# A change to a kernel

A Trainium2 kernel in Tile. Each change is traced through the code before it is run; then its result is given, and at the end why.

## The inputs

From the reference program:

~~~python
D_MODEL = 1024
BATCH = 1
SEQ = 256
DEPTH = 1
CHUNK = 64
GLA_HEADS = 4
GLA_DK = 64
GLA_DV = 128
GLA_GATE_RANK = 16
GLA_TAU = 16.0
ATT_HEADS = 8
ATT_DH = 64
IDX_HEADS = 8
IDX_DH = 32
TOPK_MAX = 256
Q_BLOCK = CHUNK
REL_BUCKETS = 32
REL_MAX_DIST = 128
N_GROUPS = 4
EXPERTS_PER_GROUP = 8
N_EXPERTS = N_GROUPS * EXPERTS_PER_GROUP
EXPERT_TOPK = 2
D_EXPERT = 128
EPS = 1e-6
GLA_QK_W = GLA_HEADS * GLA_DK
GLA_V_W = GLA_HEADS * GLA_DV
ATT_W = ATT_HEADS * ATT_DH
IDX_Q_W = IDX_HEADS * IDX_DH
SPLITS = (GLA_QK_W, GLA_QK_W, GLA_V_W, GLA_V_W, GLA_GATE_RANK, ATT_W, ATT_W, ATT_W, IDX_Q_W, IDX_DH, IDX_HEADS, D_MODEL, D_MODEL)
D_IN = 2 * GLA_QK_W + 2 * GLA_V_W + GLA_GATE_RANK + 3 * ATT_W + IDX_Q_W + IDX_DH + IDX_HEADS + 2 * D_MODEL
DEPTH_2 = 2
N_A_LAYERS = DEPTH_2 // 2
N_B_LAYERS = DEPTH_2 - N_A_LAYERS
D_FF = 2816
D_RNN = 1344
N_LRU_BLOCKS = 16
LRU_BLOCK = D_RNN // N_LRU_BLOCKS
CONV_WIDTH = 4
LRU_C = 8.0
N_HEADS = 16
HEAD_DIM = 64
Q_BLOCK_2 = 128
def setup_inputs(seed=0):
    out = dict(first_inputs(seed))
    for name, value in second_inputs(seed + 1).items():
        if name != "x":
            out[name + "_2"] = value
    return out
def setup_inputs(seed=0):
    import zlib
    import numpy as np
    out = dict(_drawn_inputs(seed))
    spreads = {}
    factors = {'g_gla': 4.161,
     'g_q': 8.0,
     'g_k': 8.0,
     'b_re': 8.0,
     'rg_b_a_2': 21.656,
     'rg_b_x_2': 8.0,
     'rel_bias': 3.267,
     'b_rg': 6.391,
     'ffn1_post_g_2': 2.727,
     'ffn2_post_g_2': 3.395,
     'kv_norm_g_2': 2.914}
    for name, (base, spread) in spreads.items():
        noise = np.random.default_rng([zlib.crc32(name.encode()), seed]).standard_normal(out[name].shape)
        drawn = base * np.exp(spread * noise) if base else spread * noise
        out[name] = jnp.asarray(drawn.astype(out[name].dtype))
    for name, factor in factors.items():
        out[name] = (out[name] * factor).astype(out[name].dtype)
    return out
~~~

## The kernel

This version passes the check below. Parts that the changes do not touch are left out, as marked.

~~~python
import math
from contextlib import ExitStack
import numpy as np
import concourse.bass as bass
import concourse.tile as tile
from concourse import mybir
F32 = mybir.dt.float32
FR = mybir.dt.float32r
I32 = mybir.dt.int32
ALU = mybir.AluOpType
AF = mybir.ActivationFunctionType
AX = mybir.AxisListType
PSUM = bass.MemoryType.PSUM
D = 1024
# ... lines 15 to 17 left out
RNN = 1344
RT = 11
RP = RT * 128
BLK = 84
FA = (2, 2)
OVF = (2, 0)
FB = (3, 0, 1, 0)
TAIL = {('ffn1', 0): 4, ('ffn2', 0): 4, ('ffn1', 1): 3, ('ffn2', 1): 4}
EPS = 1e-6
NEG = -1.0e30
FILL = -3.0e38
MARK = -3.3e38
PAIRS = [(m, k) for m in range(RT) for k in range(RT)
# ... lines 31 to 37 left out
def _rows(w, r0, nk):
    return w[r0:r0 + 128 * nk].reshape(nk, 128, -1).transpose(1, 0, 2).reshape(128, -1)
def _rows4(w, c0):
    return w.reshape(4, 128, 1024)[:, :, c0:c0 + 512].transpose(1, 0, 2).reshape(128, -1)
def _bucket():
# ... lines 43 to 45 left out
    large = 8 + (np.log(nf / np.float32(8)) / np.float32(math.log(16)) * np.float32(8)).astype(np.int32)
    large = np.minimum(large, 15)
    return np.where(rel > 0, 16, 0) + np.where(n < 8, n, large)
def constants():
    p = np.arange(128)[:, None]
    c = np.arange(128)[None, :]
    parts = [
# ... lines 53 to 64 left out
    cst = np.ascontiguousarray(np.concatenate([np.asarray(a, np.float32) for a in parts], 1))
    oh = np.ascontiguousarray((np.arange(32)[:, None] == _bucket()[None, :]).astype(np.float32))
    return cst, oh, np.eye(128, dtype=np.float32)
C_ID, C_LT, C_TS, C_TI, C_CI, C_CA, C_AD, C_IO, C_ON, C_W4, C_W8, C_GO = (
# ... lines 69 to 71 left out
def pack(i):
# ... lines 73 to 97 left out
    def ffn(n, l):
        g, u, d = (i[f'{n}_w_{s}_2'][l] for s in ('gate', 'up', 'down'))
        for j in range(NJ):
            ch.append(_cols(g, 256 * j))
            ch.append(_cols(u, 256 * j))
            if 2 <= j < NJ + 2 - TAIL[n, l]:
                ch.append(_rows(d, 256 * (j - 2), 2))
        for j in range(NJ - TAIL[n, l], NJ):
            ch.append(_rows(d, 256 * j, 2))
    ffn('ffn1', 0)
    rw = i['rg_w_in_2'][0]
    pad = z(1024, RP - RNN)
    rg = np.concatenate([rw[:, RNN:], pad, rw[:, :RNN], pad], 1)
    for j in range(6):
        ch.append(_cols(rg, 256 * j))
    lw = z(4, 128, 16, 128)
    n = 0
    wa, wx = i['rg_w_a_2'][0], i['rg_w_x_2'][0]
    for m, k in PAIRS:
        for s, ww in enumerate((wa, wx)):
# ... lines 118 to 121 left out
                m0, m1 = max(lo, m * 128), min(hi, m * 128 + 128)
                if k0 < k1 and m0 < m1:
                    t[k0 - k * 128:k1 - k * 128, m0 - m * 128:m1 - m * 128] = ww[b, k0 - lo:k1 - lo, m0 - lo:m1 - lo]
            lw[n // 16, :, n % 16] = t
            n += 1
    ch += [lw[j].reshape(128, 2048) for j in range(4)]
    for j in range(6, 11):
        ch.append(_cols(rg, 256 * j))
    ro = np.concatenate([i['rg_w_out_2'][0], z(1536 - RNN, 1024)], 0)
    for j in range(6):
        ch.append(_rows(ro, 256 * j, 2))
    ffn('ffn2', 0)
    kv = i['w_kv_2']
    for j in (4, 5, 6, 7, 0, 1, 2, 3):
        ch.append(_cols(kv, 256 * j))
    ffn('ffn1', 1)
# ... lines 138 to 141 left out
    ffn('ffn2', 1)
    cst, oh, idn = constants()
    def rt(v):
        v = v.reshape(-1, RNN)
        v = np.concatenate([v, z(v.shape[0], RP - RNN)], 1)
        return v.reshape(-1, RT, 128).transpose(2, 0, 1).reshape(128, -1)
# ... lines 148 to 151 left out
    out = {
        'ws': np.stack(ch),
        'cst': cst, 'oh': oh, 'idn': idn,
# ... lines 155 to 160 left out
        'x': i['x'].reshape(T, D),
    }
    return {k: np.ascontiguousarray(v) for k, v in out.items()}
def build(tc, A, out, dbg=None, stop=None, lookback=(5, 8, 8)):
    nc = tc.nc
    dbg = dbg or (lambda name, ap: None)
    with ExitStack() as ctx:
        _build(tc, nc, A, out, dbg, stop, lookback, ctx)
def _build(tc, nc, A, out, dbg, stop, wbufs, ctx):
    E = ctx.enter_context
    V, S, G, PE = nc.vector, nc.scalar, nc.gpsimd, nc.tensor
    cp = E(tc.tile_pool(name="cp", bufs=1))
    mm = E(tc.tile_pool(name="mm", bufs=2, space=PSUM))
    wr = E(tc.tile_pool(name="wr", bufs=wbufs[0]))
    wh = E(tc.tile_pool(name="wh", bufs=wbufs[1]))
    wl = E(tc.tile_pool(name="wl", bufs=wbufs[2]))
    sm = E(tc.tile_pool(name="sm", bufs=4))
    tp = E(tc.tile_pool(name="tp", bufs=3))
    gp = E(tc.tile_pool(name="gp", bufs=2))
    xp = E(tc.tile_pool(name="xp", bufs=1))
    dr = E(tc.tile_pool(name="dr", bufs=1, space=bass.MemoryType.DRAM))
    def pm(tag="A"):
        return mm.tile([128, 512], F32, name="ps" + tag)
    def wide(tag):
        return [pm(tag), pm(tag)]
    def half(tag="half"):
        return tp.tile([128, 512], F32, name=tag, bufs={"half": 3, "hA": 4, "hC": 4}[tag])
    def accs2():
        return [[pm("C"), pm("C")], [pm("D"), pm("D")]]
# ... lines 190 to 192 left out
    class Chunk:
        def __init__(self, nk, eng="AVAV", pool=None):
            src = A['ws'][ci[0]]
            ci[0] += 1
            self.per = nk // 2
            self.t = []
            for q in range(2):
                hi = (pool or wh).tile([128, 1024], FR, name="hi")
                lo = (pool or wl).tile([128, 1024], FR, name="lo")
                rq = wr.tile([128, 1024], F32, name="raw")
                nc.sync.dma_start(rq, src[:, q * 1024:q * 1024 + 1024])
                if eng[2 * q] == "A":
                    S.copy(hi, rq)
                else:
                    V.tensor_copy(hi, rq)
                (V if eng[2 * q + 1] == "V" else G).tensor_tensor(lo, rq, hi.bitcast(F32), op=ALU.subtract)
                self.t.append(tuple(z.rearrange("p (k n) -> p k n", k=self.per) for z in (hi, lo)))
        def at(self, k, c0, n):
            return tuple(z[:, k % self.per, c0:c0 + n] for z in self.t[k // self.per])
    class Plain:
        def __init__(self, hi, lo):
            self.t = (hi, lo)
        def at(self, k, c0, n):
            return tuple(z[:, k, c0:c0 + n] for z in self.t)
    def split(hi, lo, src):
        S.copy(hi, src)
        V.tensor_tensor(lo, src, hi.bitcast(F32), op=ALU.subtract)
# ... lines 220 to 230 left out
    def ix(w, *s):
        return tuple(q[s] for q in w)
    h = cp.tile([128, 2, D], F32, name="h")
    xr = A['x'].rearrange("(a p) d -> p a d", p=128)
    idt = cp.tile([128, 128], F32, name="idt")
    nc.sync.dma_start(h[:, 0], xr[:, 0])
    cst = cp.tile([128, A['cst'].shape[1]], F32, name="cst")
    mhalf = cp.tile([128, 8], F32, name="mhalf")
    V.memset(mhalf, -0.5)
    S.activation(sm.tile([128, 8], F32, name="m8"), mhalf, AF.Square)
    flip = cst[:, C_ID:C_ID + 128]
    ones = cst[:, C_ON:C_ON + 128]
    def gain(name):
        t = gp.tile([128, D], F32, name="g")
        nc.sync.dma_start(t, bcast_rows(A['bg'][BG.index(name):BG.index(name) + 1], D))
        return t
    def rsq(y, v, n):
        G.tensor_tensor(y, v, mhalf[:, 0:n], op=ALU.pow)
    def rstd(parts, mul=1.0, meanwhile=lambda j: None):
        ss = sm.tile([128, 2], F32, name="ss")
        v = sm.tile([128, 1], F32, name="v")
# ... lines 252 to 262 stand in the diff
    def transpose_split(src, dst, tt, k0, ptag="B"):
        p = pm(ptag)
# ... lines 265 to 267 left out
        s = (slice(None), slice(k0, k0 + 4), slice(tt * 128, tt * 128 + 128))
# ... lines 269 to 271 left out
    def pre_a(tt, gb, r=None):
        parts = []
        for hf in range(2):
            s = slice(hf * 512, hf * 512 + 512)
            o = half()
            V.tensor_tensor(o, h[:, tt, s], gb[:, s], op=ALU.mult)
            parts.append(o)
        r = r or hnorm(tt)
        V.tensor_scalar(parts[0], parts[0], r, None, op0=ALU.mult)
        S.activation(parts[1], parts[1], AF.Copy, scale=r)
        return parts, r
    def pre_b(tt, parts, dst, ptag="B"):
        for hf in range(2):
            transpose_split(parts[hf], dst, tt, hf * 4, ptag)
    def pre(tt, gb, dst):
        pre_b(tt, pre_a(tt, gb)[0], dst)
    def newx(n="x"):
        return xp.tile([128, 8, T], FR, name=n + "h"), xp.tile([128, 8, T], FR, name=n + "l")
    def ws(o, W, c0, x, nk=8):
        for k in range(nk):
            mm3(o, W.at(k, c0, 128), ix(x, slice(None), k), k == 0, k == nk - 1)
    def ts(o, x, tt, W, c0, n, nk=8):
        for k0 in range(0, nk, 4):
            for a, b in ((0, 0), (0, 1), (1, 0)):
                for k in range(k0, k0 + 4):
                    mmf(o, x[a][:, k, tt * 128:tt * 128 + 128], W.at(k, c0, n)[b], a + b + k == 0,
                        a == 1 and k == nk - 1)
    def kchunk(eng="AVAV"):
        return Chunk(8, eng)
    def attend_a(qT_, kT_, g4, qt, bias, op, add=None):
        nk = 128 * (qt + 1)
        ps = [pm("A").rearrange("p (a k) -> p a k", a=2) for _ in range(2)]
        for a in range(2):
            for pq in range(2):
                r0 = 64 * pq
                mmf(ps[pq][:, a, 0:nk], qT_[r0:r0 + 64, g4 * 2 + a, qt * 128:qt * 128 + 128],
                    kT_[r0:r0 + 64, g4 * 2 + a, 0:nk])
        out = []
        for pq in range(2):
            lg = half(("hA", "hC")[pq]).rearrange("p (a k) -> p a k", a=2)[:, :, 0:nk]
            mx = sm.tile([128, 2], F32, name="mx2")
            sr = sm.tile([128, 2], F32, name="sr2")
            for a in range(2):
                V.tensor_tensor_reduce(out=lg[:, a], in0=ps[pq][:, a, 0:nk], in1=bias(pq, a), scale=1.0, scalar=FILL,
                                       op0=op, op1=ALU.max, accum_out=mx[:, a:a + 1])
            if add is None:
                V.tensor_scalar(mx, mx, -1.0, None, op0=ALU.mult)
            else:
                V.tensor_tensor(mx, mx, add(pq), op=ALU.add)
                V.scalar_tensor_tensor(mx, mx, -1.0, add(pq), op0=ALU.mult, op1=ALU.add)
# ... lines 322 to 328 left out
    def attend_b(lgs, v, g4, qt, out_split, eye, tag="C"):
# ... lines 330 to 340 left out
        for a in range(2):
            for kt in range(qt + 1):
                for pq in range(2):
                    hh = g4 * 4 + 2 * a + pq
                    r0 = 64 * pq
# ... lines 346 to 354 left out
    gb = gain('g_mix')
    nc.sync.dma_start(idt, A['idn'])
    X = newx()
# ... lines 358 to 364 left out
    with ExitStack() as fctx:
# ... lines 366 to 381 left out
        def add_ts(nj, tag, done, eng="AVAP"):
# ... lines 383 to 486 left out
        for tt in range(2):
# ... lines 488 to 491 left out
        S.activation(e, e, AF.Exp, scale=-1.0)
        S.activation(e, e, AF.Ln, bias=ones[:, 0:1])
        V.scalar_tensor_tensor(ls, pz, 0.0, e, op0=ALU.min, op1=ALU.subtract)
        fill()
        wiT = []
        for tt in range(2):
# ... lines 498 to 511 left out
        for tt in range(2):
# ... lines 513 to 517 left out
        S.activation(e2, ps, AF.Exp, scale=1.0 / 16)
        S.activation(dec.rearrange("p a c -> p (a c)"), pd[:, 0:8], AF.Exp, scale=1.0 / 16)
        V.tensor_tensor(ka, kaps[0], e2, op=ALU.mult)
        mb, mneg = [], []
        for qt in range(2):
            nk = 128 * (qt + 1)
            sc = ft.tile([128, 256], F32, name="q", bufs=4)[:, 0:nk]
            for hp in range(4):
                p = pm("AB"[hp % 2]).rearrange("p (a k) -> p a k", a=2)
                for a in range(2):
                    hh = hp + 4 * a
                    r0 = 32 * hp
# ... lines 530 to 552 left out
        for c in (0, 2, 1, 3):
            r0 = 64 * (c % 2)
# ... lines 555 to 575 left out
        of = []
# ... lines 577 to 592 left out
        for tt in range(2):
# ... lines 594 to 624 left out
        def biases(qt, g4):
            nk = 128 * (qt + 1)
            bts = []
            for pq in range(2):
# ... lines 629 to 631 left out
                G.tensor_tensor(bt, bt, mb[qt].rearrange("p (o k) -> p o k", o=1).to_broadcast([128, 2, nk]),
                                op=ALU.add)
                bts.append(bt)
            return bts
        def at_a(i):
            bts = biases(*order[i])
            lgs[i] = attend_a(qT, kT, order[i][1], order[i][0], lambda pq, a: bts[pq][:, a], ALU.add)
# ... lines 639 to 653 left out
        def mixed(s, p):
            t, x0, x1 = flat(gbt, s), flat(mx[0], s), flat(mx[1], s)
            V.scalar_tensor_tensor(t, t, 1.0, p, op0=ALU.add, op1=ALU.mult)
            V.tensor_tensor(t, t, flat(prod, s), op=ALU.add)
            S.activation(x0, t, AF.Copy, scale=0.5)
            V.scalar_tensor_tensor(x1, t, 0.5, x0.bitcast(F32), op0=ALU.mult, op1=ALU.subtract)
# ... lines 660 to 665 left out
    with ExitStack() as mctx:
        ME = mctx.enter_context
        mp = ME(tc.tile_pool(name="mp", bufs=1))
        mt = ME(tc.tile_pool(name="mt", bufs=2))
        gb = gain('g_ffn')
        xs = (mp.tile([128, 2, D], FR, name="xsh"), mp.tile([128, 2, D], FR, name="xsl"))
        oh = mp.tile([128, 2, 4], F32, name="oh")
        wi = mp.tile([128, 2, 8], F32, name="wi")
        po = accs2()
        WO = [Chunk(2) for _ in range(4)]
        def w_out(tt, k0, k1):
            for nh in range(2):
                for k in range(k0, k1):
                    mm3(po[tt][nh], ix(mx, slice(None), k, slice(tt * 128, tt * 128 + 128)),
                        WO[k // 2].at(k % 2, nh * 512, 512), k == 0, k == 7)
                if k1 == 8:
                    s = slice(nh * 512, nh * 512 + 512)
                    V.tensor_tensor(h[:, tt, s], po[tt][nh], h[:, tt, s], op=ALU.add)
        def first_max(v, n, w0, o, mval):
            q = mt.tile([128, 8], F32, name="fq")
            qm = sm.tile([128, 1], F32, name="fm")
# ... lines 687 to 693 stand in the diff
            parts, turned = [], []
# ... lines 695 to 708 stand in the diff
            for k in range(8):
                mmf(p[:, 0:36], turned[k // 4][:, (k % 4) * 128:(k % 4) * 128 + 128], wrt[:, k], k == 0, k == 7)
# ... lines 711 to 723 stand in the diff
            V.tensor_scalar(ng, gm, -1.0, None, op0=ALU.mult)
            ex = mt.tile([128, 4], F32, name="ex")
            S.activation(ex, L[:, 0:4], AF.Exp, bias=ng, accum_out=gs)
            el = mt.tile([128, 8], F32, name="el")
            V.tensor_scalar(el, L[:, 4:12], oh[:, tt, 0:1], None, op0=ALU.mult)
            for g in range(1, 4):
                V.scalar_tensor_tensor(el, L[:, 4 + 8 * g:12 + 8 * g], oh[:, tt, g:g + 1], el, op0=ALU.mult, op1=ALU.add)
            o1 = mt.tile([128, 8], F32, name="o1")
            o2 = mt.tile([128, 8], F32, name="o2")
            first_max(el, 8, C_W8, o1, m1)
            V.scalar_tensor_tensor(el, o1, FILL, el, op0=ALU.mult, op1=ALU.add)
            first_max(el, 8, C_W8, o2, m2)
            e2 = col("e2")
            V.tensor_scalar(e2, m2, m1, None, op0=ALU.subtract)
            S.activation(e2, e2, AF.Exp)
            dn = col("dn")
            V.scalar_tensor_tensor(dn, e2, 1.0, gs, op0=ALU.add, op1=ALU.mult)
            V.reciprocal(dn, dn)
            V.scalar_tensor_tensor(o1, o2, e2, o1, op0=ALU.mult, op1=ALU.add)
            V.tensor_scalar(wi[:, tt], o1, dn, None, op0=ALU.mult)
        w_out(0, 0, 4)
        w_out(1, 0, 4)
# ... lines 746 to 753 stand in the diff
        rk = mp.tile([128, 2], F32, name="rk")
        for tt in range(2):
            p = pm()
            mmf(p[:, 0:4], ones, cst[:, C_GO:C_GO + 4], True, False)
            if tt:
# ... lines 759 to 772 stand in the diff
                for tt in range(2):
                    for q in range(2):
                        k0 = (part * 2 + k) * 128
                        mmf(p[:, k * 256:k * 256 + 256], xs[q][:, tt, k0:k0 + 128], sel[:, tt], tt + q == 0, tt + q == 2)
            s = slice(part * 2, part * 2 + 2)
            for g in range(2):
                split(xg[g][0][:, s], xg[g][1][:, s], p.rearrange("p (k g s) -> p g k s", k=2, g=2)[:, g])
        def weights_of(sel, g, pool=mt):
            cb = pool.tile([128, 8], F32, name="cb")
            p = pm("B")
            for tt in range(2):
                mmf(p[:, 0:8], sel[:, tt, g * 128:g * 128 + 128].bitcast(F32), wi[:, tt], tt == 0, tt == 1)
            V.tensor_copy(cb, p[:, 0:8])
            return cb
        def slots_of(sel, g, pool=mt):
            sT = pool.tile([128, 2, 128], FR, name="sT")
            p = pm("B")
            for tt in range(2):
                PE.transpose(p[:, tt * 128:tt * 128 + 128], sel[:, tt, g * 128:g * 128 + 128].bitcast(F32), idt)
            S.copy(sT, p[:, 0:256].rearrange("p (a t) -> p a t", a=2))
            return sT
        def gate(p, cb, e, pool=mt):
# ... lines 795 to 798 left out
        def turned_split(t, pool=mt):
            p = pm("B")
            PE.transpose(p[:, 0:128], t, idt)
            hd = (pool.tile([128, 128], FR, name="hdh"), pool.tile([128, 128], FR, name="hdl"))
            split(hd[0], hd[1], p[:, 0:128])
            return hd
        def halves(ya):
            yg = [tuple(half(n).bitcast(FR) for n in ("hA", "hC")) for _ in range(2)]
# ... lines 807 to 809 left out
        def scatter(yg, sT, tt, nh):
            s = slice(nh * 512, nh * 512 + 512)
            p = pm("B")
# ... lines 813 to 822 stand in the diff
        nmax = mp.tile([128, 1], F32, name="nmax")
        nint = mp.tile([128, 1], I32, name="nint")
        V.tensor_reduce(nmax, p[:, 0:4], axis=AX.X, op=ALU.max)
# ... lines 826 to 833 left out
        S.activation(e, e, AF.Exp, scale=-1.0)
        V.tensor_scalar(s_, e, 2.0, None, op0=ALU.add)
        V.reciprocal(s_, s_)
        V.tensor_tensor(s_, s_, e, op=ALU.mult)
        V.tensor_tensor(s2, s_, s_, op=ALU.mult)
        V.memset(po, 1.0 / 17)
        for q in (15, 13, 11, 9, 7, 5, 3, 1):
            V.tensor_tensor(po, po, s2, op=ALU.mult)
            V.tensor_scalar(po, po, 1.0 / q, None, op0=ALU.add)
        V.scalar_tensor_tensor(po, s_, 2.0, po, op0=ALU.mult, op1=ALU.mult)
        V.tensor_scalar(e, lam, -1.0, 0.0, op0=ALU.mult, op1=ALU.max)
        V.tensor_tensor(po, po, e, op=ALU.add)
# ... lines 846 to 848 left out
        def quarter_chunk(c, q):
            raw = half()
            nc.sync.dma_start(raw, A['ws'][c][:, q * 512:q * 512 + 512])
            w = tuple(half(n).bitcast(FR) for n in ("hA", "hC"))
            split(*w, raw)
            return w
        def overflow():
            many = nc.values_load(nint[0:1, 0:1], min_val=0, max_val=T)
            with tc.If(many > 128), ExitStack() as oc:
                ob = oc.enter_context(tc.tile_pool(name="ob", bufs=1))
                r_ = ob.tile([128, 2], F32, name="rk2")
                V.tensor_scalar(r_, rk, -128.0, None, op0=ALU.add)
                xg = tuple(mt.tile([128, 8, 128], FR, name=n, bufs=3) for n in ("xgh", "xgl"))
                sel = ob.tile([128, 2, 128], FR, name="osel")
                for g in range(4):
                    for tt in range(2):
                        V.tensor_scalar(sel[:, tt], cst[:, C_IO + g * 128:C_IO + g * 128 + 128], r_[:, tt:tt + 1], None,
                                        op0=ALU.is_equal)
                    for k in range(8):
                        p = pm("B")
                        for tt in range(2):
                            for q in range(2):
                                mmf(p[:, 0:128], xs[q][:, tt, k * 128:k * 128 + 128], sel[:, tt], tt + q == 0, tt + q == 2)
                        split(xg[0][:, k], xg[1][:, k], p[:, 0:128])
                    cb = weights_of(sel, 0, ob)
                    sT = slots_of(sel, 0, ob)
                    ya = [pm("C") for _ in range(2)]
                    for e in range(8):
                        c = c0 + (g * 4 + e // 2) * 3
                        p = pm()
                        for q in range(4):
                            w = quarter_chunk(c + 2 * (e % 2), q)
                            for k in range(2):
                                mm3(p[:, 0:256], ix(xg, slice(None), 2 * q + k),
                                    tuple(z[:, k * 256:k * 256 + 256] for z in w), q + k == 0, q + k == 4)
# ... lines 884 to 895 left out
        for g in range(4):
            if g == 2:
                sel, xgs = nsel, nxgs
            xg = xgs[g % 2]
            cb = weights_of(sel, g % 2)
            ya = [pm("CD"[g % 2]) for _ in range(2)]
            for e in range(8):
                if (g, e) == OVF:
                    overflow()
                GU = Chunk(8, "AVAP")
                if e % 2 == 0:
                    DW = Chunk(2, "AVAP")
                p = pm()
                for k in range(8):
                    if k == 4 and prev:
                        hd = turned_split(prev[3])
                    mm3(p[:, 0:256], ix(xg, slice(None), k), GU.at(k, 0, 256), k == 0, k == 7)
# ... lines 913 to 916 left out
                for task in later.pop((g, e), []):
                    task()
# ... lines 919 to 925 stand in the diff
                def put(i, ya=ya, sT=sT, yg=[]):
                    if not yg:
# ... lines 928 to 933 left out
        hd = tuple(half(n).bitcast(FR)[:, 0:T] for n in ("hA", "hC"))
        split(hd[0], hd[1], p[:, 0:T])
        yg = halves(ya)
        for tt in range(2):
            po = [pm("CA"[tt]) for _ in range(2)]
            for nh in range(2):
                for q in range(2):
                    mmf(po[nh], sT[:, tt], yg[nh][q], q == 0, False)
            for nh in range(2):
# ... lines 943 to 948 stand in the diff
        return
    def postnorm(accs, tt, gq, scaled):
        t = []
        def gained(hf):
            t.append(half())
            V.tensor_tensor(t[hf], accs[hf], gq[:, hf * 512:hf * 512 + 512], op=ALU.mult)
        r = rstd(accs, 4.0 if scaled else 1.0, gained)
        for hf in range(2):
            s = slice(hf * 512, hf * 512 + 512)
            V.scalar_tensor_tensor(h[:, tt, s], t[hf], r, h[:, tt, s], op0=ALU.mult, op1=ALU.add)
    pend = []
# ... lines 960 to 967 stand in the diff
        p1, r1 = pre_a(1, gb, r[1])
        two()
        pre_b(1, p1, X)
        return r0, r1
    def ts_a(Ws, X, tt, scale=1.0, tag="A"):
        p = pm(tag)
        for q in range(2):
            ts(p[:, q * 256:q * 256 + 256], X, tt, Ws[q], 0, 256)
        t = half("hA")
        S.activation(t, p, AF.Copy, scale=scale)
        return t
    def ts_b(t, tt, dst):
        p = pm("B")
        for k in range(4):
            PE.transpose(p[:, k * 128:k * 128 + 128], t[:, k * 128:k * 128 + 128], idt)
        dst(tt, p)
    def turned(gb, X, put, eng="AVAV", scale=1.0):
        Ws = [[], []]
        t = {}
        def a(c, tt, tag="A"):
            if not Ws[c]:
                Ws[c].extend([kchunk(eng), kchunk(eng)])
            t[c, tt] = ts_a(Ws[c], X, tt, scale, tag)
        def b(c, tt):
            ts_b(t[c, tt], tt, lambda tt, p: put(c, tt, p))
        begin(gb, X, lambda: a(0, 0), lambda: a(1, 0))
        b(0, 0)
        return a, b
    def down_pair(accs, tt, hid, DW, first, last):
# ... lines 997 to 1007 stand in the diff
            hs = {}
            tail = TAIL[n, l]
            def dn(j, tts=(0, 1)):
                if dw[j] is None:
                    dw[j] = Chunk(2, pool=wd if nd and j < NJ - 2 else None)
                for tt in tts:
                    down_pair(accs, tt, hid[j], dw[j], j == 0, j == NJ - 1)
            def newhid(j):
                hid[j] = (hp.tile([128, 2, T], FR, name="hh", bufs=4), hp.tile([128, 2, T], FR, name="hl", bufs=4))
            def gu_a(j, tt):
                if gu[j] is None:
                    gu[j] = (kchunk(), kchunk())
                    newhid(j)
                p = pm()
                for q in range(2):
                    ts(p[:, q * 256:q * 256 + 256], X, tt, gu[j][q], 0, 256)
                t = hp.tile([128, 256], F32, name="hs")
                S.activation(t, p[:, 0:256], AF.Silu)
                V.tensor_tensor(t, t, p[:, 256:512], op=ALU.mult)
                hs[j, tt] = t
            def gu_b(j, tt):
                p = pm("B")
                for f in range(2):
                    PE.transpose(p[:, f * 128:f * 128 + 128], hs[j, tt][:, f * 128:f * 128 + 128], idt)
                s = (slice(None), slice(None), slice(tt * 128, tt * 128 + 128))
                split(hid[j][0][s], hid[j][1][s], p[:, 0:256].rearrange("p (f t) -> p f t", f=2))
            def gu_ws(j):
                W2 = (kchunk(), kchunk())
                newhid(j)
                ps = []
                for W, tg in zip(W2, "AB"):
                    p = pm(tg)
                    for m in range(2):
                        ws(p[:, m * T:m * T + T], W, m * 128, X)
                    ps.append(p)
                    if j == 2 and tg == "A":
                        gu_b(1, 1)
                t = hp.tile([128, 512], F32, name="hs")
# ... lines 1046 to 1052 stand in the diff
            gu_a(1, 1)
            gu_b(0, 1)
            for j in range(2, NJ):
# ... lines 1056 to 1060 left out
            postnorm(accs[0], 0, gq, True)
            for j in range(NJ - tail, NJ):
                dn(j, (1,))
            pend.append(lambda: postnorm(accs[1], 1, gq, True))
    def out_proj(xT, nt, gq):
        accs = accs2()
        nj = (nt + 1) // 2
        Ws = [None] * nj
        def part(j, tt):
            if Ws[j] is None:
                Ws[j] = Chunk(2)
            for f in range(2):
                k = 2 * j + f
                if k >= nt:
                    continue
                for nh in range(2):
                    mm3(accs[tt][nh], xT(k, slice(tt * 128, tt * 128 + 128)),
                        Ws[j].at(f, nh * 512, 512), k == 0, k == nt - 1)
        for j in range(nj - 3):
            part(j, 0)
            part(j, 1)
        for tt in range(2):
            for j in range(nj - 3, nj):
                part(j, tt)
        postnorm(accs[0], 0, gq, False)
        pend.append(lambda: postnorm(accs[1], 1, gq, False))
    def lru(l):
        with ExitStack() as c2:
            cw = par[:, 0:44].rearrange("p (k i) -> p k i", k=4)
            cb = par[:, 44:55]
            gb, gq = gain(f'mix_pre_g_2{l}'), gain(f'mix_post_g_2{l}')
            X = newx()
            lt = c2.enter_context(tc.tile_pool(name="lt", bufs=50))
            def tile_(dt=F32):
                return lt.tile([128, T], dt, name="t")
            rec, rs, ge, aa, th, sq = ([None] * RT for _ in range(6))
            cur = [None, -1]
            def intile(i):
                if cur[1] != i // 2:
                    cur[0], cur[1] = kchunk("AVAP" if i < RT else "VVVP"), i // 2
                return cur[0], (i % 2) * 128
            raw = [tile_() for _ in range(8)]
            def put(c, tt, p):
                for f in range(4):
                    (S.copy if f % 2 else V.tensor_copy)(raw[4 * c + f][:, tt * 128:tt * 128 + 128],
                                                         p[:, f * 128:f * 128 + 128])
            ta, tb = turned(gb, X, put, "AVAP")
# ... lines 1108 to 1111 left out
            for i in (0, 1, 2, 3, 8, 4, 5, 6, 7, 9, 10):
                if i < 8:
                    p = raw[i]
                else:
                    W, c0 = intile(i)
                    p = pm("AB"[i % 2])
                    ws(p[:, 0:T], W, c0, X)
                r = rec[i] = tile_()
                S.activation(r, p[:, 0:T], AF.Identity, bias=cb[:, i:i + 1], scale=cw[:, 3, i:i + 1])
                for k in range(3):
                    sh = 3 - k
                    V.scalar_tensor_tensor(r[:, sh:T], p[:, 0:T - sh], cw[:, k, i:i + 1], r[:, sh:T],
                                           op0=ALU.mult, op1=ALU.add)
                rs[i] = (tile_(FR), tile_(FR))
# ... lines 1126 to 1129 left out
            def gate_in(m):
                j = (m + 1) // 2
                if m % 2 or m == 0:
                    banks[j] = pm("CDCDAB"[j])
                W, c0 = intile(RT + m)
                ws(banks[j][:, (m + 1) % 2 * T:(m + 1) % 2 * T + T], W, c0, X)
            gate_in(0)
            lw = [None] * 4
            n = 0
            last = None
            for m in range(RT):
                p = pm("AB"[m % 2])
                prs = [pr for pr in PAIRS if pr[0] == m]
                n0 = n
                for s in range(2):
                    for q, (_, k) in enumerate(prs):
                        nn = n0 + 2 * q + s
                        if lw[nn // 16] is None:
                            lw[nn // 16] = Chunk(16, "VPVP")
                        mm3(p[:, s * T:s * T + T], lw[nn // 16].at(nn % 16, 0, 128), rs[k],
                            q == 0, q == len(prs) - 1)
                n = n0 + 2 * len(prs)
                ti = half("hA").rearrange("p (s t) -> p s t", s=2)
                for s in range(2):
                    S.activation(ti[:, s], p[:, s * T:s * T + T], AF.Tanh, bias=bh[:, s * 11 + m:s * 11 + m + 1],
                                 scale=0.5)
                aa[m], th[m] = tile_(), tile_()
                S.activation(aa[m], ti[:, 0], AF.Exp, bias=nsp[:, 0, m:m + 1], scale=nsp[:, 0, m:m + 1])
                last = S.activation(th[m], ti[:, 0], AF.Tanh, bias=nsp[:, 1, m:m + 1], scale=nsp[:, 1, m:m + 1])
                V.scalar_tensor_tensor(rec[m], ti[:, 1], 1.0, rec[m], op0=ALU.add, op1=ALU.mult)
                V.scalar_tensor_tensor(rec[m], aa[m], 1.0, rec[m], op0=ALU.add, op1=ALU.mult)
            def after(a, b):
                tc.add_manual_dep(b.ins, a.ins.name,
                                  mybir.DependencyInfo(mybir.DependencyClass.NoSync, mybir.DependencyReason.DATA),
                                  reason="one activation table at a time")
            for m in range(RT):
                q = S.activation(th[m], th[m], AF.Sqrt, scale=0.25)
                after(last, q)
                lastq = q
                V.tensor_tensor(th[m], th[m], rec[m], op=ALU.mult)
                V.tensor_tensor_scan(rec[m], aa[m], th[m], 0.0, op0=ALU.mult, op1=ALU.add)
                dbg(f'lru{m}', rec[m])
            for m in range(RT):
                if m:
                    gate_in(m)
                if m % 2 and m < RT - 1:
                    continue
                j = (m + 1) // 2
                g_ = half("hC")
# ... lines 1179 to 1181 left out
                for i in ([0] if m == 0 else [m - 1, m]):
                    o = (i + 1) % 2 * T
                    G.tensor_tensor(rec[i], rec[i], g_[:, o:o + T], op=ALU.mult)
# ... lines 1185 to 1191 stand in the diff
        return
    lru(0)
# ... lines 1194 to 1197 left out
    ffn('ffn2', 0)
    with ExitStack() as actx:
        kp = actx.enter_context(tc.tile_pool(name="kp", bufs=1))
        K_ = kp.tile([128, 8, T], F32, name="K")
        Vv = kp.tile([128, 2, D], F32, name="Vv")
        bf = kp.tile([16, 1], F32, name="bf")
        nc.scalar.dma_start(bf, bass.AP(tensor=A['bs'].tensor, offset=A['bs'].offset + 36, ap=[[1, 16], [1, 1]]))
        cq = kp.tile([128, 2, 16], F32, name="cq")
        cT = kp.tile([16, T], F32, name="cT")
        d3 = dr.tile([16, T], F32, name="d3")
        xk = ExitStack()
        xkp = xk.enter_context(tc.tile_pool(name="xk", bufs=1))
        gb = gain('kv_norm_g_2')
        X = (xkp.tile([128, 8, T], FR, name="kxh"), xkp.tile([128, 8, T], FR, name="kxl"))
        def vproj(c, tt):
            if not Ws[c]:
                Ws[c].extend([kchunk(), kchunk()])
            p = pm("AB"[c])
            for q in range(2):
                ts(p[:, q * 256:q * 256 + 256], X, tt, Ws[c][q], 0, 256)
            S.copy(Vv[:, tt, c * 512:c * 512 + 512], p)
        Ws = [[], []]
        rk_ = begin(gb, X, lambda: vproj(0, 0), lambda: vproj(1, 0))
        rkv = []
        for r_ in rk_:
            t = kp.tile([128, 1], F32, name=f"rkv{len(rkv)}")
            V.tensor_copy(t, r_)
            rkv.append(t)
        vproj(0, 1)
        vproj(1, 1)
        p = pm()[0:16, 0:T]
        ws_f = Plain(wfh, wfl)
        for k in range(8):
            mm3(p, ws_f.at(k, 0, 16), ix(X, slice(None), k), k == 0, k == 7)
        z = kp.tile([16, T], F32, name="fz")
        e = kp.tile([16, T], F32, name="fe")
        S.activation(e, p, AF.Abs, bias=bf)
        S.activation(e, e, AF.Exp, scale=-1.0)
        S.activation(e, e, AF.Ln, bias=ones[0:16, 0:1])
        V.tensor_scalar(z, p, bf, 0.0, op0=ALU.add, op1=ALU.min)
        V.tensor_tensor(e, z, e, op=ALU.subtract)
        V.memset(z, 1.0)
        V.tensor_tensor_scan(cT, z, e, 0.0, op0=ALU.mult, op1=ALU.add)
        nc.gpsimd.dma_start(d3, cT)
        p = pm()
        for tt in range(2):
            PE.transpose(p[:, tt * 16:tt * 16 + 16], cT[:, tt * 128:tt * 128 + 128], idt[0:16, 0:16])
        V.tensor_copy(cq.rearrange("p a b -> p (a b)"), p[:, 0:32])
        for j in range(4):
            W = kchunk()
            p = pm("AB"[j % 2])
            for m in range(2):
                ws(p[:, m * T:m * T + T], W, m * 128, X)
            S.copy(K_[:, 2 * j:2 * j + 2].rearrange("p a t -> p (a t)"), p)
        xk.close()
        ffn('ffn1', 1, r=rkv, nd=0)
        with ExitStack() as c2:
            ap_ = c2.enter_context(tc.tile_pool(name="ap", bufs=1))
            at = c2.enter_context(tc.tile_pool(name="at", bufs=2))
            gb, gq = gain('mix_pre_g_21'), gain('mix_post_g_21')
            X = newx()
            qT = ap_.tile([128, 8, T], F32, name="aq")
            def put(c, tt, p):
                S.copy(qT[:, 4 * c:4 * c + 4, tt * 128:tt * 128 + 128], p.rearrange("p (k t) -> p k t", k=4))
            ta, tb = turned(gb, X, put, scale=0.125)
            tb(1, 0)
            oT = (ap_.tile([128, 8, T], FR, name="oh"), ap_.tile([128, 8, T], FR, name="ol"))
            cm = cst[:, C_CA:C_CA + 128].rearrange("p (o k) -> p o k", o=1).to_broadcast([128, 4, 128])
            accs = accs2()
            WO = [None] * 4
            def heads(hg, qt):
# ... lines 1269 to 1272 left out
                G.tensor_tensor(ck[:, :, nk - 128:nk], ck[:, :, nk - 128:nk], cm, op=ALU.add)
                def c_of(pq):
                    return cq[:, qt, hg * 4 + pq:hg * 4 + 4:2]
                lgs = attend_a(qT, K_, hg, qt, lambda pq, a: ck[:, a * 2 + pq], ALU.subtract, c_of)
                return lgs, Vv, hg, qt, oT, idt, "D"
            def w_o(j, tt):
                if WO[j] is None:
                    WO[j] = Chunk(2)
# ... lines 1281 to 1307 left out
    for tt in range(2):
        nc.sync.dma_start(orr[:, tt], h[:, tt])
def kernel(**inputs):
# ... lines 1311 to 1314 left out
    A = {k[3:-5]: nc.dram_tensor(k, v.shape, mybir.dt.from_np(v.dtype), kind="ExternalInput").ap()
# ... lines 1316 to 1321 left out
~~~

## The check

Each version is built for the chip and then run in the instruction-level simulator with its race detector on. The run must end, and the outputs must be finite and agree with the reference within bounds. A version can fail by a data race, a semaphore race, a deadlock, NaN or inf, wrong values, a read of memory that it has not written, or a refusal by the build. The simulator fills memory that was never written with NaN and refuses most reads of bytes that still belong to an earlier tile. Tile gives a tile its slot at its first write; tiles of one tag take their slots in the order in which the code first writes them, while other ready work may be reordered; a deadlock over slots is found when the kernel is built.

## Change 1, to the kernel above

~~~diff
--- before.py
+++ after.py
@@ -252,11 +252,9 @@
         y = sm.tile([128, 1], F32, name="y")
         for j, p_ in enumerate(parts):
             junk = tp.tile([128, 512], F32, name="junk", bufs=1)
-            S.activation(junk, p_, AF.Square, accum_out=ss[:, j:j + 1])
-            if j == 0:
-                V.tensor_scalar(v, ss[:, 0:1], mul / D, mul * EPS, op0=ALU.mult, op1=ALU.add)
-            else:
-                V.scalar_tensor_tensor(v, ss[:, 1:2], mul / D, v, op0=ALU.mult, op1=ALU.add)
+            S.activation(junk, p_, AF.Square, scale=math.sqrt(mul / D), accum_out=ss[:, j:j + 1])
+            if j:
+                V.tensor_scalar(v, ss[:, 0:1], ss[:, 1:2], mul * EPS, op0=ALU.add, op1=ALU.add)
                 rsq(y, v, 1)
             meanwhile(j)
         return y
@@ -687,7 +685,7 @@
             V.tensor_reduce(mval, v, axis=AX.X, op=ALU.max)
             V.scalar_tensor_tensor(q[:, 0:n], v, mval, cst[:, w0:w0 + n], op0=ALU.is_equal, op1=ALU.mult)
             V.tensor_reduce(qm, q[:, 0:n], axis=AX.X, op=ALU.max)
-            V.tensor_scalar(o, q[:, 0:n], qm, None, op0=ALU.is_equal)
+            return V.tensor_scalar(o, q[:, 0:n], qm, None, op0=ALU.is_equal)
         def col(nm):
             return sm.tile([128, 1], F32, name=nm)
         def route(tt):
@@ -695,14 +693,14 @@
             for hf in range(2):
                 s = slice(hf * 512, hf * 512 + 512)
                 o = half()
-                V.tensor_tensor(o, h[:, tt, s], gb[:, s], op=ALU.mult)
+                gained = V.tensor_tensor(o, h[:, tt, s], gb[:, s], op=ALU.mult)
                 parts.append(o)
             for hf in range(2):
                 p = pm("B")
                 for k in range(4):
                     PE.transpose(p[:, k * 128:k * 128 + 128], parts[hf][:, k * 128:k * 128 + 128], idt)
                 t = half("hA")
-                S.copy(t, p)
+                copied = S.copy(t, p)
                 turned.append(t)
             r = hnorm(tt)
             p = pm()
@@ -711,13 +709,16 @@
             L = mt.tile([128, 36], F32, name="L")
             V.scalar_tensor_tensor(L, p[:, 0:36], r, bs[:, 0:36], op0=ALU.mult, op1=ALU.add)
             gm = col("gm")
-            first_max(L[:, 0:4], 4, C_W4, oh[:, tt], gm)
-            for hf in range(2):
-                s = slice(hf * 512, hf * 512 + 512)
-                S.activation(xs[0][:, tt, s], parts[hf], AF.Copy, scale=r)
-                V.scalar_tensor_tensor(xs[1][:, tt, s], parts[hf], r, xs[0][:, tt, s].bitcast(F32),
-                                       op0=ALU.mult, op1=ALU.subtract)
-            return L, gm
+            chosen = first_max(L[:, 0:4], 4, C_W4, oh[:, tt], gm)
+            def scaled(held):
+                for hf in range(2):
+                    s = slice(hf * 512, hf * 512 + 512)
+                    with tc.issue_after(copied.ins):
+                        S.activation(xs[0][:, tt, s], parts[hf], AF.Copy, scale=r)
+                    with tc.issue_after(held.ins):
+                        V.scalar_tensor_tensor(xs[1][:, tt, s], parts[hf], r, xs[0][:, tt, s].bitcast(F32),
+                                               op0=ALU.mult, op1=ALU.subtract)
+            return L, gm, scaled, gained, chosen
         def weigh(tt, L, gm):
             gs, m1, m2 = col("gs"), col("m1"), col("m2")
             ng = col("ng")
@@ -746,8 +747,9 @@
         w_out(0, 4, 8)
         r0 = route(0)
         w_out(1, 4, 8)
-        weigh(0, *r0)
         r1 = route(1)
+        r0[2](r1[3])
+        r1[2](r1[4])
         for tt in range(2):
             dbg(f'h1_{tt}', h[:, tt])
         dbg('oh', oh)
@@ -759,14 +761,14 @@
                 mmf(p[:, 0:4], ones, oh[:, 0], False, False)
             mmf(p[:, 0:4], cst[:, C_TS:C_TS + 128], oh[:, tt], False, True)
             t4 = mt.tile([128, 4], F32, name="t4")
-            V.tensor_tensor(t4, p[:, 0:4], oh[:, tt], op=ALU.mult)
-            V.tensor_reduce(rk[:, tt:tt + 1], t4, axis=AX.X, op=ALU.add)
+            V.tensor_tensor_reduce(out=t4, in0=p[:, 0:4], in1=oh[:, tt], scale=1.0, scalar=0.0, op0=ALU.mult,
+                                   op1=ALU.add, accum_out=rk[:, tt:tt + 1])
         def choose(g0):
             sel = mt.tile([128, 2, 256], FR, name="sel")
             for tt in range(2):
-                V.tensor_scalar(sel[:, tt], cst[:, C_IO + g0 * 128:C_IO + g0 * 128 + 256], rk[:, tt:tt + 1], None,
-                                op0=ALU.is_equal)
-            return sel, [tuple(mt.tile([128, 8, 128], FR, name=n, bufs=3) for n in ("xgh", "xgl")) for _ in range(2)]
+                picked = V.tensor_scalar(sel[:, tt], cst[:, C_IO + g0 * 128:C_IO + g0 * 128 + 256], rk[:, tt:tt + 1],
+                                         None, op0=ALU.is_equal)
+            return sel, picked, [tuple(mt.tile([128, 8, 128], FR, name=n, bufs=3) for n in ("xgh", "xgl")) for _ in range(2)]
         def gather(sel, xg, part):
             p = pm("B")
             for k in range(2):
@@ -813,10 +815,12 @@
             for q in range(2):
                 mmf(p, sT[:, tt], yg[nh][q], q == 0, q == 1)
             V.tensor_tensor(h[:, tt, s], p, h[:, tt, s], op=ALU.add)
-        sel, xgs = choose(0)
+        sel, picked, xgs = choose(0)
         for part in range(4):
             gather(sel, xgs, part)
-        weigh(1, *r1)
+        with tc.issue_after(picked.ins):
+            weigh(0, *r0[:2])
+            weigh(1, *r1[:2])
         p = pm()
         for tt in range(2):
             mmf(p[:, 0:4], ones, oh[:, tt], tt == 0, tt == 1)
@@ -919,7 +923,7 @@
                 if e == 1:
                     sT = slots_of(sel, g % 2)
                 if g == 1 and e == 2:
-                    nsel, nxgs = choose(2)
+                    nsel, _, nxgs = choose(2)
                     for part in range(4):
                         later.setdefault((1, 3 + part), []).append(lambda part=part: gather(nsel, nxgs, part))
             if g < 3:
@@ -943,6 +947,9 @@
                 mm3(po[nh], ix(hd, slice(None), slice(tt * 128, tt * 128 + 128)), DW.at(1, nh * 512, 512), False, True)
                 s = slice(nh * 512, nh * 512 + 512)
                 V.tensor_tensor(h[:, tt, s], po[nh], h[:, tt, s], op=ALU.add)
+            if tt == 0:
+                gb1 = gain('ffn1_pre_g_20')
+                early = pre_a(0, gb1)
     for tt in range(2):
         dbg(f'h2_{tt}', h[:, tt])
     if stop == 'moe':
@@ -960,8 +967,8 @@
     def flush():
         while pend:
             pend.pop()()
-    def begin(gb, X, one, two, r=(None, None)):
-        p0, r0 = pre_a(0, gb, r[0])
+    def begin(gb, X, one, two, r=(None, None), early=None):
+        p0, r0 = early or pre_a(0, gb, r[0])
         pre_b(0, p0, X)
         flush()
         one()
@@ -997,11 +1004,12 @@
         for f, nh in (((0, 0), (1, 0), (0, 1), (1, 1)) if last else ((0, 0), (0, 1), (1, 0), (1, 1))):
             mm3(accs[tt][nh], ix(hid, slice(None), f, slice(tt * 128, tt * 128 + 128)),
                 DW.at(f, nh * 512, 512), first and f == 0, last and f == 1)
-    def ffn(n, l, r=(None, None), nd=4):
+    def ffn(n, l, r=(None, None), nd=4, gb=None, early=None):
         with ExitStack() as c2:
             hp = c2.enter_context(tc.tile_pool(name="hp", bufs=2))
             wd = c2.enter_context(tc.tile_pool(name="wd", bufs=nd or 1))
-            gb, gq = gain(f'{n}_pre_g_2{l}'), gain(f'{n}_post_g_2{l}')
+            gb = gb or gain(f'{n}_pre_g_2{l}')
+            gq = gain(f'{n}_post_g_2{l}')
             X = newx()
             accs = accs2()
             hid, dw, gu = [None] * NJ, [None] * NJ, [None] * NJ
@@ -1046,7 +1054,7 @@
                 S.activation(t, ps[0], AF.Silu)
                 V.tensor_tensor(t, t, ps[1], op=ALU.mult)
                 split(hid[j][0], hid[j][1], t.rearrange("p (a t) -> p a t", a=2))
-            begin(gb, X, lambda: gu_a(0, 0), lambda: gu_a(1, 0), r)
+            begin(gb, X, lambda: gu_a(0, 0), lambda: gu_a(1, 0), r, early)
             gu_b(0, 0)
             gu_a(0, 1)
             gu_b(1, 0)
@@ -1185,7 +1193,7 @@
                     rs[i] = (tile_(FR), tile_(FR))
                     split(rs[i][0], rs[i][1], rec[i])
             out_proj(lambda k, sl: ix(rs[k], slice(None), sl), RT, gq)
-    ffn('ffn1', 0)
+    ffn('ffn1', 0, gb=gb1, early=early)
     if stop == 'ffn':
         flush()
     if stop == 'ffn':
~~~

### Trace

1. The diff, hunk by hunk.
- `rstd`: the scale moves into the Square activation; `v` is now written once, at j == 1, from `ss[:, 0:1]` and `ss[:, 1:2]`.
- `first_max` returns its last instruction.
- `route`: `gained` and `copied` keep instructions. The loop that fills `xs` becomes a closure `scaled(held)` with `tc.issue_after`. Five values are returned. Tags touched: "half", "hA".
- Call site: `weigh(0, ...)` leaves. After `route(1)` come `r0[2](r1[3])` and `r1[2](r1[4])`.
- Rank: multiply and reduce become one `tensor_tensor_reduce` into `rk`.
- `choose` returns `picked` as well; both call sites unpack three values.
- Both `weigh` calls now follow `gather`, under `issue_after(picked.ins)`.
- MoE tail: at tt == 0, `gb1` (tag "g") and `early = pre_a(0, gb1)` (two "half" tiles).
- `begin` and `ffn` accept `early` and `gb`; `ffn('ffn1', 0)` passes them.

2. `rstd` arithmetic. Is the value the same? Square of x·sqrt(mul/D), summed, is mul/D times the sum of squares. `V.tensor_scalar(v, ss[:, 0:1], ss[:, 1:2], mul * EPS, op0=ALU.add, op1=ALU.add)` gives both sums plus mul·EPS, as the old two lines did. One pointer scalar in fp32 and one immediate are legal on the Vector engine. Both `ss` columns are written by the two activations before the read at j == 1. The two operands start in the same quadrant. Closed.

3. `route` and its slots. `half` is `tp.tile([128, 512], F32, name=tag, bufs={"half": 3, "hA": 4, "hC": 4}[tag])`, so tag "half" has three slots. Each `route` call makes two: `o = half()` for hf 0 and 1, first written by `gained = V.tensor_tensor(o, h[:, tt, s], gb[:, s], op=ALU.mult)`. Trip by trip:
- route(0), hf 0: tile P00 takes a slot.
- route(0), hf 1: tile P01 takes a second slot.
- route(1), hf 0: tile P10 takes the third slot.
- route(1), hf 1: tile P11 finds none free and needs P00, P01 or P10 released.

4. When are those released? A tile is released after all of its accessors. P00 is read by the transposes in route(0), and also by `S.activation(xs[0][:, tt, s], parts[hf], AF.Copy, scale=r)` and `V.scalar_tensor_tensor(xs[1][:, tt, s], parts[hf], r, ...)`, now in `scaled`. P01 has the same readers with hf 1. Before the change these readers stood inside route(0), ahead of route(1), so P00 and P01 were free by the time P11 was wanted. Now route(0) returns without them and they come from `r0[2](r1[3])`, after route(1). P10 is held by `r1[2]`, later still.

5. Can the scheduler bring `scaled` of tile 0 forward, so that P00 is freed before P11's first write? The data would allow it: `parts`, `r` and `xs` are ready once route(0) is done, and other ready work may be reordered. The edge decides. `r0[2](r1[3])` passes `held = r1[3]`. The return is `return L, gm, scaled, gained, chosen`, so index 3 is `gained`. After the loop in route(1), `gained` names the hf 1 instruction, the first write of P11. `with tc.issue_after(held.ins):` adds an edge to that instruction from each instruction traced in the block on its engine. Both are on `V`, so both `scalar_tensor_tensor` instructions of tile 0 must come after P11's first write.

6. The cycle, written out. P11's first write waits for a slot of "half". P00 and P01 are freed only after tile 0's two `V.scalar_tensor_tensor` reads. Those reads wait for P11's first write. P10, the third slot, waits for `r1[2]` with `held = chosen`. `chosen` depends on route(1)'s logits, which multiply both `turned` halves, and `turned[1]` is the transpose of P11. All three slots are therefore closed behind P11's own write. A fourth slot does not exist: the line defining `half` is printed and the diff leaves it alone. No order of the ready work breaks this.

7. Could the edge be harmless if the tag were different per call? `half()` passes the default "half" from both `route` calls, and the name sets the tag with its bufs, so P00 to P11 share three slots. Earlier "half" tiles could only take slots away. The finding holds.

8. `issue_after(copied.ins)` on the Scalar engine: `copied` for tile 0 is route(0)'s own second `S.copy(t, p)`, which needs only P01's transposes. That edge closes on itself without a cycle.

9. Rank: `V.tensor_tensor_reduce(out=t4, in0=p[:, 0:4], in1=oh[:, tt], ...)` has one PSUM and one SBUF input; the Trainium skill (PSUM page) allows at most one tensor input from PSUM. With add and scalar 0.0 it writes `rk[:, tt:tt + 1]` before `choose` reads it. Closed.

10. Moved `weigh`: its readers are `wi` in `weights_of`, called in the group loop after the new place. `L` has two buffers in `mt` and two live tiles, and `gm` four in `sm`. It does not write `oh`. Its edge points to `picked`, which needs `rk` and not `wi`. Closed.

11. `early`: both column halves of `h[:, 0]` are added before `pre_a(0, gb1)`. It takes two "half" slots, and the printed tt == 1 trip takes none; `pre_b(0, p0, X)` reads them first in `begin`. Tag "g" has two slots: `gb1` takes the one that `g_ffn` does not hold, and `gq` replaces `g_ffn`, whose last read is in `route`. The pools are outer ones, so closing `mctx` does not free them. Closed.

12. Weighing. The printed lines give one fault, certain on every schedule: a cycle between the fourth "half" tile's slot and the instructions ordered behind that tile's first write. It is met while Tile allocates slots, before any value exists. The forecast is that the build finds a deadlock over the slots of "half".

Verdict before the run: it deadlocks (chance of passing: 4 in 100).

### Result

The version deadlocked.

~~~text
DeadlockException: Deadlock detected!
Tile g_7736 (needed by I-7737, InstDMACopy from kernel.py::245) is waiting for a slot of tag 'g' (without tag= or offset=, a tile's tag is its name) of pool 'gp' (bufs=2); all of that tag's slots are held by g_2377, g_7697.
Tile half_2582 (needed by I-2583, InstTensorTensor from kernel.py::696) is waiting for a slot of tag 'half' (without tag= or offset=, a tile's tag is its name) of pool 'tp' (bufs=3); all of that tag's slots are held by half_2509, half_2511, half_2580.
Tile psA_2774 (needed by I-2775, InstMatmult from kernel.py::225) is waiting for a slot of tag 'psA' (without tag= or offset=, a tile's tag is its name) of pool 'mm' (bufs=2); all of that tag's slots are held by psA_2607, psA_2639.
Tile hi_2942 (needed by I-2946, InstTensorCopy from kernel.py::205) is waiting for a slot of tag 'hi' (without tag= or offset=, a tile's tag is its name) of pool 'wh' (bufs=8); all of that tag's slots are held by hi_2821, hi_2827, hi_2833, hi_2839, hi_2873, hi_2879, hi_2930, hi_2936.
Tile raw_3054 (needed by I-3055, InstDMACopy from kernel.py::203) is waiting for a slot of tag 'raw' (without tag= or offset=, a tile's tag is its name) of pool 'wr' (bufs=5); all of that tag's slots are held by raw_2944, raw_2950, raw_2996, raw_3002, raw_3048.
If the tiles on a line above must be live at the same time, raise bufs= for their tag or give some of them another tag.
  line 1326, in kernel: with tile.TileContext(nc) as tc:
~~~

## Trying a fix

Steps 3 to 6 found this fault: half_2582 is P11, waiting at kernel.py::696 while half_2509, half_2511 and half_2580, namely P00, P01 and P10, hold all three slots. The repair anchors tile 0's scaling to P10's write, which needs no slot that the scaling frees.

~~~diff
--- before.py
+++ after.py
@@ -694,5 +694,6 @@
                 s = slice(hf * 512, hf * 512 + 512)
                 o = half()
-                gained = V.tensor_tensor(o, h[:, tt, s], gb[:, s], op=ALU.mult)
+                made = V.tensor_tensor(o, h[:, tt, s], gb[:, s], op=ALU.mult)
+                gained = gained if hf else made
                 parts.append(o)
             for hf in range(2):
~~~

P10 takes the third slot, tile 0's scaling may then run and release P00 and P01, and P11 takes one of them. Tile 1's scaling still follows chosen, which no longer waits on a closed slot. The waits on g, psA, hi and raw look like followers of P11. No space is added. The remaining risk is a second fault behind this one, in the moved weigh calls or the early normalisation, which the trace closed. Chance of passing: 87 in 100.

The patched version passed the check.

The patched version passed, so the build got past the slots and the simulated values held; it was not run on a chip. The patch cures the fault: tile 0's `V.scalar_tensor_tensor` pair now waits for the hf 0 write of `route(1)`. It gives up one part of the order asked for: the hf 1 gain needs the slot of P00 or P01, so at least one of that pair must now come before it, and the other may. A fourth slot for "half" would be another place to mend only with space freed for it, untested and dearer in space.

## Why change 1 failed

The deciding rule comes from the description of Tile printed with the check and from its release rule: a tile takes its slot at its first write, and the slot frees only after all accessors of the earlier tile. Where no other slot of the tag can come free, an order edge placed on a first write must therefore not hold back the reads that free its slot.

On a chip. The build stops while the instructions are being ordered, so no program exists and nothing reaches a chip.

The trace in hindsight. The forecast was right. Steps 5 and 6 decided it and hold: index 3 of the returned tuple is `gained`, which after the loop names the hf 1 write.

Step 11 calls `pre_a`, whose `hnorm` is left out, but its count of "half" slots rests on printed lines. Its claim about the slots of tag "g" supposes that any other "g" tile made in the left-out lines has been released by then. The other waits in the message were followers: they went away with the one edge moved and nothing else changed.

The stopped build tested no values. The patched version keeps the lines that steps 2, 9, 10 and 11 closed, and it passed with them together; no run tested any of them alone. No second fault showed.

To carry over. When a change defers a tile's last readers behind a later instruction with `tc.issue_after`, check whether that instruction is itself the first write of a tile of the same tag, or depends on one, and count the tiles live at that write against the tag's `bufs`.
